# A change to a kernel

A Trainium2 kernel in Tile. Each change is traced through the code before it is run; then its result is given, and at the end why.

## The inputs

From the reference program:

~~~python
D_MODEL = 2048
BATCH = 1
SEQ = 512
DEPTH = 1
HEAD_DIM = 128
A_Q_HEADS = 8
A_KV_HEADS = 2
A_GROUP = A_Q_HEADS // A_KV_HEADS
WINDOW = 128
A_BLOCK = 128
B_HEADS = 8
GRID_W = 64
WIN_H = 8
WIN_W = 16
Q_COL_BLOCK = 16
K_COL_SPAN = Q_COL_BLOCK + WIN_W
D_FF = 5632
CONV_W = 3
ROPE_THETA = 10000.0
EPS = 1e-6
NEG = -1e30
A_Q_DIM = A_Q_HEADS * HEAD_DIM
A_KV_DIM = A_KV_HEADS * HEAD_DIM
B_DIM = B_HEADS * HEAD_DIM
IN_SPLITS = [A_Q_DIM, A_KV_DIM, A_KV_DIM, B_DIM, B_DIM, B_DIM, D_MODEL, D_MODEL]
IN_COLS = sum(IN_SPLITS)
kernel_name = "hybrid_window_gqa_natten_convglu"
_drawn_inputs = setup_inputs
def setup_inputs(seed: int = 0) -> dict:
    key = jax.random.key(seed)
    ks = jax.random.split(key, 20)
    f32 = jnp.float32
    def nrm(k, shape, scale):
        return jax.random.normal(k, shape, f32) * scale
    L = DEPTH
    return {
        "x": jax.random.normal(ks[0], (BATCH, SEQ, D_MODEL), f32),
        "norm_mix": 1.0 + nrm(ks[1], (L, D_MODEL), 0.02),
        "w_in": nrm(ks[2], (L, D_MODEL, IN_COLS), D_MODEL ** -0.5),
        "a_q_norm": 1.0 + nrm(ks[3], (L, HEAD_DIM), 0.02),
        "a_k_norm": 1.0 + nrm(ks[4], (L, HEAD_DIM), 0.02),
        "a_sink": nrm(ks[5], (L, A_Q_HEADS), 0.5),
        "b_q_norm": 1.0 + nrm(ks[6], (L, HEAD_DIM), 0.02),
        "b_k_norm": 1.0 + nrm(ks[7], (L, HEAD_DIM), 0.02),
        "b_rpb": nrm(ks[8], (L, B_HEADS, 2 * WIN_H - 1, 2 * WIN_W - 1), 0.1),
        "w_branch_a": nrm(ks[9], (L, A_Q_DIM, D_MODEL), A_Q_DIM ** -0.5),
        "w_branch_b": nrm(ks[10], (L, B_DIM, D_MODEL), B_DIM ** -0.5),
        "w_out": nrm(ks[11], (L, D_MODEL, D_MODEL), D_MODEL ** -0.5),
        "norm_ffn": 1.0 + nrm(ks[12], (L, D_MODEL), 0.02),
        "w_up": nrm(ks[13], (L, D_MODEL, 2 * D_FF), D_MODEL ** -0.5),
        "conv_w": nrm(ks[14], (L, CONV_W, 2 * D_FF), CONV_W ** -0.5),
        "conv_b": nrm(ks[15], (L, 2 * D_FF), 0.01),
        "w_down": nrm(ks[16], (L, D_FF, D_MODEL), D_FF ** -0.5),
    }
def setup_inputs(seed=0):
    import zlib
    import numpy as np
    out = dict(_drawn_inputs(seed))
    spreads = {}
    factors = {'norm_mix': 8.0,
     'a_q_norm': 8.0,
     'a_k_norm': 8.0,
     'a_sink': 8.0,
     'b_q_norm': 8.0,
     'b_k_norm': 8.0,
     'b_rpb': 6.726,
     'norm_ffn': 3.904,
     'conv_b': 7.769}
    for name, (base, spread) in spreads.items():
        noise = np.random.default_rng([zlib.crc32(name.encode()), seed]).standard_normal(out[name].shape)
        drawn = base * np.exp(spread * noise) if base else spread * noise
        out[name] = __import__('jax').numpy.asarray(drawn.astype(out[name].dtype))
    for name, factor in factors.items():
        out[name] = (out[name] * factor).astype(out[name].dtype)
    return out
~~~

## The kernel

This version passes the check below. Parts that the changes do not touch are left out, as marked.

~~~python
import math
from collections import deque
from contextlib import ExitStack
from functools import partial
import concourse.bass as bass
import concourse.tile as tile
from concourse import mybir
from concourse.masks import make_identity
from concourse._compat import with_exitstack
F32 = mybir.dt.float32
F32R = mybir.dt.float32r
AF = mybir.ActivationFunctionType
ALU = mybir.AluOpType
AX = mybir.AxisListType
PSUM = bass.MemoryType.PSUM
P = 128
D = 2048
S = 512
NT = S // P
KD = D // P
D_FF = 5632
HD = 128
EPS = 1e-6
ISQ = 1.0 / math.sqrt(HD)
KEPT = (("gffn", 16), ("conv_w", 264), ("conv_b", 88))
SMALLS = (("gqb", 1), ("gkb", 1), ("sink", 8), ("gqa", 128), ("gka", 128),
          ("cos", 256), ("sin", 256), ("mask_a", 384))
N_SLOTS, N_EXTRA, N_P, N_TR, N_QR, AHEAD = 56, 8, 8, 4, 7, 400
FILL, EDGE = 124, 120
FIRST_HEAD, BETWEEN_HEADS, AHEAD_OF_ROWS = 24, 9.5, 4
READY = (2, 4, 6, 9, 12, 15, 16, 16)
LOADS = 1, 2, 3, 5, 6, 7, 8, 9
SPLITS = 3, 4, 5, 7, 8, 9, 10, 11
AHEAD_OF_SPLITS = 5, 6, 7, 9, 10, 11, 12
C_QA, C_KVA, C_QB, C_KB, C_VB, C_GA, C_GB = 0, 1024, 1536, 2560, 3584, 4608, 6656
# ... lines 36 to 42 left out
):
    nc = tc.nc
    pool = lambda name, bufs, **kw: ctx.enter_context(tc.tile_pool(name=name, bufs=bufs, **kw))
# ... lines 46 to 48 left out
    big = pool("big", 1)
    pool("edge", 1, side="right").tile([P, EDGE], F32, tag="edge", name="edge")
    opened = {name: ExitStack() for name in ("inner", "loads", "rest")}
    def open_(stack, name, **kw):
        return opened[stack].enter_context(
            tc.tile_pool(name=name, bufs=1, reuse_waits="tile", **kw))
# ... lines 55 to 57 left out
    ffn["ahead"], ffn["limit"] = 1, -1
    extra = open_("loads", "extra", side="right")
    att = {}
    first_banks = pool("pmm", 4, space=PSUM)
    more_banks = open_("inner", "pmm1", space=PSUM)
    banks = {"mm": deque([first_banks] * 4 + [more_banks] * 4)}
    def slot(dt=F32):
        return big.tile([P, S], dt, tag="s", name="s", bufs=N_SLOTS)
    def sums_slot(j):
        if j >= N_EXTRA // 4:
            return slot(F32R)
        return extra.tile([P, S], F32R, tag="e", name="e", bufs=N_EXTRA)
    def scratch():
        return tmp["p"].tile([P, S], F32, tag="t", name="t", bufs=tmp["n"])
    def bank(tag):
        banks[tag].rotate(-1)
        bufs = 4 if tag == "mm" else N_TR
        return banks[tag][-1].tile([P, S], F32, tag=tag, name=tag, bufs=bufs)
    def dma(dst, src):
        tc.keep_in_program_order(nc.sync.dma_start(dst, src))
    def mm(o, l, r, start, stop):
        return nc.tensor.matmul(
            o, l, r, start=start, stop=stop, skip_group_check=True).ins
    gmix = const.tile([P, KD], F32, tag="gmix", name="gmix")
    dma(gmix, norm_mix)
    warm = const.tile([P, 1], F32, tag="warm", name="warm")
    nc.vector.memset(warm, 0.0)
    nc.scalar.activation(warm, warm, AF.Square)
    ident = const.tile([P, P], F32, tag="ident", name="ident")
    make_identity(nc, ident)
    mhalf = const.tile([P, 16], F32, tag="mhalf", name="mhalf")
    nc.gpsimd.memset(mhalf, -0.5)
    ones = const.tile([P, P], F32, tag="ones", name="ones")
    nc.gpsimd.memset(ones, 1.0)
    nsink = const.tile([P, 8], F32, tag="nsink", name="nsink")
    n_kept = sum(width for _, width in KEPT)
    smalls = const.tile([P, n_kept], F32, tag="smalls", name="smalls")
    fill.tile([P, FILL], F32, tag="fill", name="fill")
    part = {}
    def parts_of(held, names):
        at = 0
        for name, width in names:
            part[name] = held[:, at:at + width]
            at += width
    parts_of(smalls, KEPT)
    gffn, cb = part["gffn"], part["conv_b"]
    cw = part["conv_w"].rearrange("p (f w) -> p f w", w=3)
    def load_masks():
        masks = att["rows"].tile([P, 1184], F32, tag="masks", name="masks")
        dma(masks[:, :small_in.shape[1] - n_kept], small_in[:, n_kept:])
        parts_of(masks, SMALLS)
        for name in ("cos", "sin"):
            part[name] = part[name].rearrange("p (t f) -> p t f", t=NT)
        nc.vector.tensor_scalar(nsink, part["sink"], -1.0, None, op0=ALU.mult)
    steps, units, queue = [], [], deque()
    at = {"load": 0, "sums": 0, "prep": 0, "use": 0}
    keep = tc.keep_in_program_order
    def step(layout, w, cols, acts, evac, k0=0, nk=KD, before=None, pre=None, post=None):
        steps.append(partial(run_step, layout, nk, acts, evac, before, pre, post))
        for k in range(k0, k0 + nk, 2):
            rows = w[k * P:(k + 2) * P]
            units.append(Tiles(
                [rows[:, c:c + n].rearrange("(b p) n -> p b n", p=P) for c, n in cols], len(units)))
    def ready(phase, d):
        while at[phase] < len(units) and at[phase] <= min(at["use"] + d, ffn["limit"]):
            at[phase] += 1
            yield units[at[phase] - 1]
    def load_units(d):
        for u in ready("load", d):
            u.load()
    def prep_to(n, hooks=((), (), ()), **kw):
        for i in range(at["prep"], min(n, ffn["limit"]) + 1):
            load_units(i - at["use"])
            units[i].prep(*hooks, **kw)
            hooks = (), (), ()
            at["prep"] += 1
        run_all(*hooks)
    def run_all(*hooks):
        for works in hooks:
            for work in works:
                work()
    carried = []
    def advance(*between):
        hooks = [[*carried], [], []]
        carried.clear()
        for u in ready("sums", 2):
# ... lines 144 to 146 left out
            for place, op in zip((1, 2), ops):
                hooks[place].append(op)
            carried.extend(ops[2:])
        for place, op in enumerate(between):
            hooks[place].append(op)
        prep_to(at["use"] + 1, hooks)
        load_units(ffn["ahead"])
        make_early()
    def next_unit():
        u = units[at["use"]]
        at["use"] += 1
        return u
    def run_queued(n):
        with tc.high_priority(offset=AHEAD):
            for _ in range(min(n, len(queue))):
                queue.popleft()()
    timeline, clock = [], {"slot": 0}
    def plan(slot, work, *args):
        timeline.append((slot, len(timeline), partial(work, *args)))
    def run_planned(until):
        timeline.sort()
        with tc.high_priority(offset=AHEAD):
            while timeline and timeline[0][0] <= until:
                timeline.pop(0)[2]()
    def behind_unit():
        return tc.issue_after(last["pe"])
    def run_step(layout, nk, acts, evac, before, pre, post):
        if pre:
            pre()
        kpb, outs = 2, 4
        ps = [bank("mm") for _ in range(outs)]
        for kb in range(nk // kpb):
            if before:
                before(kb)
            u = next_unit()
            hi, lo = u.hi, u.lo
            advance()
            for o in range(outs):
                if timeline:
                    run_planned(clock["slot"])
                    clock["slot"] += 1
                for a in range(kpb):
                    k = kb * kpb + a
                    ah, al = acts[k]
                    c = slice(o * P, (o + 1) * P)
# ... lines 192 to 196 left out
                    mm(ps[o], lh, rl, False, False)
                    last["pe"] = mm(ps[o], ll, rh, False, k == nk - 1)
        for o in range(outs):
            evac(o, ps[o])
        if post:
            post()
    last = {}
    def split(src, alloc=slot, g=None):
        hi, lo = alloc(F32R), alloc(F32R)
        if g is None:
            nc.scalar.copy(hi, src)
            nc.vector.tensor_tensor(lo, src, hi.bitcast(F32), ALU.subtract)
        else:
            last["act"] = nc.scalar.activation(hi, src, AF.Copy, scale=g).ins
            last["dve"] = nc.vector.scalar_tensor_tensor(
                lo, src, g, hi.bitcast(F32), op0=ALU.mult, op1=ALU.subtract).ins
        return hi, lo
    def rs_from(ss, n, count, by, eps):
        nc.vector.tensor_scalar(ss, ss, by / count, eps, op0=ALU.mult, op1=ALU.add)
        nc.gpsimd.tensor_tensor(ss, ss, mhalf[:, :n], ALU.pow)
    def square_sum(name, k, src):
        if k == 0:
            sq = sums[name] = (
                slot() if name == "m" else tmp["p"].tile([P, S], F32, tag="sq", name="sq", bufs=1))
            nc.scalar.activation(sq, src, AF.Square)
        else:
            one = scratch()
            nc.scalar.activation(one, src, AF.Square)
            nc.vector.tensor_tensor(sums[name], sums[name], one, ALU.add)
    def row_factor(name):
        sq, b = sums[name], bank("tr" if "tr" in banks else "mm")
        for t in range(NT):
            with tc.issue_after(last["pe"]):
                nc.tensor.matmul(b[:, t:t + 1], sq[:, t * P:(t + 1) * P], ones[:, :1],
                                 start=True, stop=True)
        rs = const.tile([P, NT], F32, tag="rs" + name, name="rs")
        nc.vector.tensor_scalar(rs, b[:, :NT], 1.0 / D, EPS, op0=ALU.mult, op1=ALU.add)
        if name == "m":
            for by in (1, HD):
                rows["eps", by] = const.tile([P, NT], F32, tag=f"eps{by}", name="eps")
                nc.vector.tensor_scalar(rows["eps", by], rs, by * EPS, None, op0=ALU.mult)
        nc.gpsimd.tensor_tensor(rs, rs, mhalf[:, :NT], ALU.pow)
        def spread():
            for t in range(NT):
                dg = scratch()[:, :P]
                nc.vector.tensor_scalar(dg, ident, rs[:, t:t + 1], None, op0=ALU.mult)
                with tc.issue_after(last["pe"]):
                    nc.tensor.matmul(
                        b[:, t * P:(t + 1) * P], ones, dg, start=True, stop=True)
            row = const.tile([P, S], F32, tag="row", name="row")
            nc.scalar.copy(row, b)
            return rs, row
        return spread
    hT, h2T, rows, sums = [], [], {}, {}
    xt, squared, stage_ends = [], [], []
    def load_xT(n):
        for k in range(len(xt), len(xt) + n):
            if k == KD - 2:
                held["x"] = quad("u")
            xt.append(slot() if k < KD - 2 else held["x"][:, k % 2])
            dma(xt[k], x_t[k * P:(k + 1) * P])
    def first_loads():
        ffn["limit"] = stage_ends[0]
        load_xT(1)
        hT.append(split(xt[0], g=gmix[:, :1]))
        units[0].load(pieces=2)
        at["load"] = 1
        prep_to(0, pieces=2)
        load_xT(1)
        prep_to(1)
        load_xT(4)
    def split_hT(kb):
        done = len(hT)
        for k in range(done, READY[kb]):
            hT.append(split(xt[k], g=gmix[:, k:k + 1]))
        load_xT(min(READY[min(kb + 3, 7)] , KD) - len(xt))
        if kb == 5:
            dma(smalls, small_in[:, :n_kept])
            ffn["ahead"] = 4
        with tc.issue_after(last["act"]), tc.issue_after(last["dve"]):
            for k in range(len(squared), done):
                squared.append(square_sum("m", k, xt[k]))
        if kb == 7:
            rows["rs"], rows["m"] = row_factor("m")()
    def load_row(src):
        raw = att["rows"].tile([P, 4, HD], F32, tag="qr", name="qr", bufs=N_QR)
        dma(raw.rearrange("p h d -> p (h d)"), src)
        return raw
    def head_square(raw, nh, t, sums, by, eps):
        sq = scratch().rearrange("p (h d) -> p h d", d=HD)
        rs = sums[:, t, :nh]
        for h in range(nh):
            nc.scalar.activation(sq[:, h], raw[:, h], AF.Square, accum_out=rs[:, h:h + 1])
        rs_from(rs, nh, HD, by, eps)
    def head_norm(raw, nh, t, sums):
        nc.vector.tensor_tensor(
            raw[:, :nh], raw[:, :nh],
            sums[:, t, :nh].unsqueeze(2).to_broadcast([P, nh, HD]), ALU.mult)
    def rotary(raw, nh, g, t):
        nc.vector.tensor_tensor(
            raw[:, :nh], raw[:, :nh], g.unsqueeze(1).to_broadcast([P, nh, HD]), ALU.mult)
        r4 = raw.rearrange("p h (two f) -> p h two f", two=2)[:, :nh]
        a = scratch().rearrange("p (h two f) -> p h two f", two=2, f=HD // 2)[:, :nh]
        b = scratch().rearrange("p (h two f) -> p h two f", two=2, f=HD // 2)[:, :nh]
        cs = part["cos"][:, t].unsqueeze(1).unsqueeze(1).to_broadcast([P, nh, 2, HD // 2])
        sn = part["sin"][:, t].unsqueeze(1).unsqueeze(1).to_broadcast([P, nh, 2, HD // 2])
        nc.vector.tensor_tensor(a, r4, cs, ALU.mult)
        nc.vector.tensor_tensor(b, r4, sn, ALU.mult)
        nc.vector.tensor_tensor(r4[:, :, 0], a[:, :, 0], b[:, :, 1], ALU.subtract)
        nc.vector.tensor_tensor(r4[:, :, 1], a[:, :, 1], b[:, :, 0], ALU.add)
    def heads_T(tiles, h, g=None, grid=False):
        b = bank("tr")
        bv = b.rearrange("p (c r) -> p r c", r=8)
        for t in range(NT):
            o = bv[:, 2 * t:2 * t + 2] if grid else b[:, t * P:(t + 1) * P]
            with behind_unit():
                nc.tensor.transpose(o, tiles[t][:, h], ident)
        return split(b, g=g)
    class Rows:
        def __init__(self, src, nh, first, every, g=None, on_row=None, scaled=False):
            self.src, self.nh, self.g, self.on_row, self.scaled = src, nh, g, on_row, scaled
            self.tiles, self.loaded = [None] * NT, [None] * NT
            self.sums = small.tile([P, NT, 4], F32, tag="rq", name="rq", bufs=5)
            for t in range(NT):
                plan(first + every * t - AHEAD_OF_ROWS, self.load, t)
                plan(first + every * t, self.work, t)
        def load(self, t):
            self.loaded[t] = load_row(self.src[:, t])
        def work(self, t):
            raw, nh = self.loaded[t], self.nh
            if self.on_row:
                self.on_row(t, raw)
            by = HD if self.scaled else 1
            head_square(raw, nh, t, self.sums, by,
                        EPS if self.g is None else rows["eps", by][:, t:t + 1])
            if not self.scaled:
                head_norm(raw, nh, t, self.sums)
            if self.g is not None:
                rotary(raw, nh, part[self.g], t)
            self.tiles[t] = raw
    def split_rows(vh, vl, src, rs):
        nc.scalar.activation(vh, src, AF.Copy, scale=rs)
        nc.vector.scalar_tensor_tensor(
            vl, src, rs, vh.bitcast(F32), op0=ALU.mult, op1=ALU.subtract)
    dram = pool("dram", 1, space=bass.MemoryType.DRAM)
    out_a = [dram.tile([P, S], F32, name=f"out_a{h}") for h in range(8)]
    out_b = [dram.tile([P, S], F32, name=f"out_b{h}") for h in range(8)]
    raw_v = [dram.tile([P, 2, S], F32, name=f"raw_v{p}") for p in range(4)]
    raw_a = [dram.tile([P, NT, S], F32, name=f"raw_a{i}") for i in range(3)]
    raw_b = [dram.tile([P, NT, S], F32, name=f"raw_b{p}") for p in range(4)]
    def project_v(half, **kw):
        def evac(m, ps):
            if m % 2 == 0:
                held["v"] = quad("u")
            nc.scalar.copy(held["v"][:, m % 2], ps)
            if m % 2:
                nc.gpsimd.dma_start(raw_v[2 * half + m // 2], held["v"])
        step("f", w_in, [(C_VB + half * S, S)], hT, evac, **kw)
    def project_b(pair, **kw):
        def evac(t, ps):
            o = att["heads"].tile([P, S], F32, tag="o", name="o", bufs=2)
            nc.scalar.activation(o, ps, AF.Copy, scale=rows["rs"][:, t:t + 1])
            nc.scalar.dma_start(raw_b[pair][:, t], o)
        step("t", w_in, [(C_QB + pair * 256, 256), (C_KB + pair * 256, 256)], hT, evac,
             **kw)
    def heads_b(pair):
# ... lines 363 to 365 left out
        def load_v(h):
            held_v[h] = load_row(raw_v[pair][:, h])
        def head_v(h):
            vt = att["rows"].tile([P, S + 64], F32, tag="v", name="v", bufs=2)
            nc.vector.tensor_tensor(
                vt[:, :S].rearrange("p (c r) -> p c r", r=8),
                held_v[h].rearrange("p h d -> p (h d)").rearrange("p (r c) -> p c r", r=8),
                rows["m"].rearrange("p (r c) -> p c r", r=8), ALU.mult)
            nc.scalar.copy(vt[:, S:], vt[:, :64])
            held_v[h] = vt
        def head_v_T(h):
            b = bank("tr")
            for i in range(4):
                k0 = (S - 64, 64, 192, 320)[i]
                with behind_unit():
                    nc.tensor.transpose(
                        b[:, i * P:(i + 1) * P], held_v[h][:, k0:k0 + P], ident)
            v[h] = split(b)
        def head(dst, i, h, g):
            dst[i] = heads_T(r.tiles, h, part[g], grid=True)
        for i in range(2):
            at_v = first + (-10, -2)[i]
# ... lines 388 to 393 left out
    def heads_a():
        vh, vl = [], []
        def row_v(t, raw):
            if t % 2 == 0:
                vh.append(slot(F32R))
                vl.append(slot(F32R))
            half = slice((t % 2) * 256, (t % 2) * 256 + 256)
            split_rows(vh[-1][:, half], vl[-1][:, half],
                       raw[:, 2:].rearrange("p h d -> p (h d)"), rows["rs"][:, t:t + 1])
        def head(r, dst, h):
            dst[h] = heads_T(r.tiles, h)
        kv, k = Rows(raw_a[0], 2, 0, 2, "gka", on_row=row_v), [None] * 2
        for h in range(2):
            plan(12 + 2 * h, head, kv, k, h)
        for half in range(2):
            first = FIRST_HEAD + BETWEEN_HEADS * 4 * half
            r = Rows(raw_a[1 + half], 4, (7, 40)[half], (2, 3)[half], "gqa", scaled=True)
            q = [None] * 4
            for i in range(4):
                plan(first - 5 + 3 * i, head, r, q, i)
                head_a(half * 4 + i, first + BETWEEN_HEADS * i, q, k, (vh, vl), r.sums, i)
    BANDS = tuple(
        (max(0, j - 1) * P, (min(4, j + 2) - max(0, j - 1)) * P, 0, S, 0) for j in range(4))
    WINDOWS = (0, 256, 0, 192, 64), (64, 256, 0, S, 0), (192, 256, 0, S, 0), (256, 256, 64, S, 0)
    BAND_CHUNKS = tuple(
        (max(0, i - 1), 1, [i * P - BANDS[j][0] for j in range(max(0, i - 1), min(4, i + 2))])
        for i in range(4))
    WINDOW_CHUNKS = (0, 3, (0, P)), (0, 1, (P, 0)), (1, 1, (P, 0)), (2, 1, (P, 0))
    BAND_GROUPS, WINDOW_GROUPS = ((0, 3), (1,), (2,)), ((0, 1), (2, 3))
    class Head:
        def __init__(self, dst, at, q, k, v_at, add_bias, spans, chunks, groups, sink=None, grid=False):
            self.dst, self.q, self.k, self.v_at, self.add_bias = dst, q, k, v_at, add_bias
            self.spans, self.chunks, self.groups = spans, chunks, groups
            self.sink, self.grid, self.p, self.live, self.b = sink, grid, [], [], {}
            for n in range(2):
                plan(at + 1.5 * n, self.scores, 2 * n)
            at += BETWEEN_HEADS + 0.75
            for n in range(len(groups)):
                plan(at + 2.5 * n, self.turn, n)
                plan(at + 2.5 * n + 4, self.values, n)
        def small(self, name):
            return small.tile([P, 4], F32, tag=name, name=name)
        def scores(self, first):
# ... lines 437 to 439 left out
            for j in (first, first + 1):
# ... lines 441 to 444 left out
                kh, kl = k[0][:, k0:k0 + n], k[1][:, k0:k0 + n]
                with behind_unit():
                    mm(b[:, :n], qh, kh, True, False)
                    mm(b[:, :n], qh, kl, False, False)
                    mm(b[:, :n], ql, kh, False, True)
                s = att["p"].tile([P, 384], F32, tag="p", name="p", bufs=N_P)
                p = s[:, place:place + end - start]
                self.add_bias(j, k0 + start, end - start, b[:, start:end], p)
                nc.vector.tensor_reduce(self.nm[:, j:j + 1], p, AX.X, ALU.max, negate=True)
                if end - start < n:
                    gap = (0, place) if place else (end - start, n)
                    nc.gpsimd.memset(s[:, gap[0]:gap[1]], 0.0)
                self.p.append(s)
                self.live.append(p)
            nm, two = self.nm, slice(first, first + 2)
            if self.sink is not None:
# ... lines 461 to 476 left out
        def turn(self, n):
# ... lines 478 to 485 left out
            ph, pl = (
                att["heads"].tile([P, S], F32R, tag=tag, name=tag, bufs=2) for tag in ("ph", "pl"))
# ... lines 488 to 490 left out
        def values(self, n):
# ... lines 492 to 507 left out
            res = att["heads"].tile([P, S], F32, tag="o", name="o", bufs=2)
# ... lines 509 to 514 left out
    def head_b(h, at, q, k, v, i):
        held_bias = {}
        def load_bias():
            held_bias["b"] = att["heads"].tile([P, 640], F32, tag="bias", name="bias", bufs=2)
            dma(held_bias["b"], bias_b[:, h * 640:(h + 1) * 640])
        def add_bias(j, k0, n, ps, s):
            off = (0, 192, 192, 448)[j]
            nc.vector.scalar_tensor_tensor(
                s, ps, ISQ, held_bias["b"][:, off:off + n], op0=ALU.mult, op1=ALU.add)
# ... lines 524 to 527 left out
    def head_a(h, at, q, k, v, scale, i):
        g = h // 4
        def add_bias(j, k0, n, ps, s):
            off = k0 - j * P + P
            nc.vector.scalar_tensor_tensor(
                s, ps, scale[:, j, i:i + 1], part["mask_a"][:, off:off + n],
                op0=ALU.mult, op1=ALU.add)
        def v_at(kt):
            c = (kt % 2) * 256 + g * P
            return v[0][kt // 2][:, c:c + P], v[1][kt // 2][:, c:c + P]
        Head(out_a[h], at, lambda: q[i], lambda: k[g], v_at, add_bias,
             BANDS, BAND_CHUNKS, BAND_GROUPS, sink=h)
    early, fetched, added, windows = deque(), deque(), deque(), []
    class Product:
        def __init__(self, w, first, kept, turn):
            self.w, self.first, self.turn = w, first, turn
            self.kept = dram.tile([P, 4, 256], F32, name=f"sums{first}") if kept else None
            self.made = False
        def load(self):
            f = self.f = load_tile()
            dma(f[:, 0:2], self.w[:, 1])
            if self.made:
                dma(f[:, 2], self.w[:, 0, 0])
                dma(f[:, 3:], self.kept)
            else:
                dma(f[:, 2:4], self.w[:, 0])
        def sums(self):
            if self.made:
                return []
            f = self.f
            add = lambda *args: keep(nc.vector.tensor_tensor(*args, ALU.add))
            return [
                lambda: add(f[:, 4:2:-1], f[:, 1:3],
                            f[:, 3].unsqueeze(1).to_broadcast([P, 2, 256])),
                lambda: add(f[:, 6], f[:, 3], f[:, 1]),
                lambda: add(f[:, 5], f[:, 6], f[:, 0])]
        def fetch(self):
            if "q" in ffn:
                x = quad("uo"[len(early) % 2]).rearrange("p b (h n) -> p b h n", h=2)
                self.early = x[:, 0], x[:, 1]
            else:
                self.early = [slot().rearrange("p (h n) -> p h n", h=2) for _ in range(2)]
            for b, x in enumerate(self.early):
                keep(nc.gpsimd.dma_start(x, self.w[:, b]))
        def add(self):
            a, b = self.early
            add = lambda *args: keep(nc.vector.tensor_tensor(*args, ALU.add))
            add(a[:, 0], a[:, 0], a[:, 1])
            add(a[:, 1], a[:, 1], b[:, 1])
            add(b[:, 1], a[:, 0], b[:, 1])
            add(b[:, 0], b[:, 1], b[:, 0])
        def store(self):
            for i, o in enumerate(self.early):
                keep(nc.scalar.dma_start(self.kept[:, 2 * i:2 * i + 2], o))
            self.made = True
        def prep(self, *hooks):
            forms = []
            for b, (tag, n) in enumerate((("a", 4), ("b", 3))):
                run_all(hooks[b])
                at = 28 if self.turn and b else 16
                hi, lo = (
                    ffn[tag].tile(
# ... lines 590 to 599 left out
    def load_tile():
        return ffn["f"].tile(
            [P, ffn["width"], 256], F32, tag="f", name="f", bufs=ffn["bufs"])
    def make_early():
        u, wide = at["use"], "q" in ffn
        while added and u - added[0][1] >= 1 + wide:
            added.popleft()[0].store()
        if fetched and u - fetched[0][1] >= 2:
            e = fetched.popleft()[0]
            e.add()
            added.append((e, u))
        if early and any(a <= u < b - 4 and u % n for a, b, n in windows):
            early[0].fetch()
            fetched.append((early.popleft(), u))
    def quad(tag):
        return ffn["q"].tile([P, 2, S], F32, tag=tag, name=tag, bufs=2)
    def form_sums(src):
        y = src.rearrange("p j (t n) -> p (j t) n", t=2)
        one, two = (scratch().rearrange("p (t n) -> p t n", t=2) for _ in range(2))
        t = one[:, 0], one[:, 1], two[:, 0], two[:, 1]
        keep(nc.vector.tensor_tensor(
            one, y[:, 3::-3], y[:, 1].unsqueeze(1).to_broadcast([P, 2, 256]), ALU.subtract))
        keep(nc.vector.tensor_tensor(t[2], t[0], y[:, 0], ALU.add))
        keep(nc.vector.tensor_tensor(t[3], t[2], y[:, 2], ALU.subtract))
        return y, one, two
    def forms(src):
        y, one, two = form_sums(src)
        all_ = y[:, 0], y[:, 2], two[:, 1], one[:, 1], one[:, 0], two[:, 0], y[:, 3]
        res = [slot(F32R) for _ in all_]
        for i in (0, 1, 6, 4, 3, 5, 2):
            v, o = all_[i], res[i]
            nc.scalar.copy(o[:, :256], v)
            nc.vector.tensor_tensor(o[:, 256:], v, o[:, :256].bitcast(F32), ALU.subtract)
        return [(o[:, :256], o[:, 256:]) for o in res]
    def products(w, pairs, acts, evac, before=None, after=None, kept=(), total=None, layout="f"):
        n = len(pairs)
        def run():
            ps = []
            for i in range(n):
                if before:
                    before(i)
                u = next_unit()
                for f in (0, 1, 2, 3, 5, 6, 4) if i == n - 1 else range(7):
                    if i == 0:
                        ps.append(bank("mm"))
                    (wh, wl), (ah, al) = u.parts[f], acts[i][f]
                    for m in range(2):
# ... lines 647 to 651 left out
                        mm(o, lh, rl, False, False)
                        last["pe"] = mm(o, ll, rh, False, i == n - 1 and m == 1)
                advance(*(combine(ps, evac, total) if i == n - 1 else ()))
                run_queued(1)
                if after:
                    after(i)
        steps.append(run)
        for i in range(n):
            u = Product(w[pairs[i]], len(units), i in kept, i == 0)
            units.append(u)
            if i in kept:
                early.append(u)
    class Tiles:
        at = 0, 32
        def __init__(self, w, first):
            self.w, self.first = w, first
        def load(self, pieces=1):
            self.f = load_tile()[:, :4]
            view, c = self.f.rearrange("p (b c) n -> p b (c n)", b=2), 0
            for w in self.w:
                n = w.shape[-1]
                for b in range(pieces):
                    b = slice(b, 2 if pieces == 1 else b + 1)
                    dma(view[:, b, c:c + n], w[:, b])
                c += n
        def sums(self):
            return []
        def prep(self, *hooks, pieces=1):
            hi, lo = (
                ffn["a"].tile(
                    [P, 1024 + 32], F32R, tag=f"{half}a{self.first % 2}",
                    name="w" + half, bufs=1)[:, o:o + 1024].rearrange(
                        "p (f n) -> p f n", f=4)
                for half, o in zip("hl", self.at))
            n = 4 // pieces
            for c in range(0, 4, n):
# ... lines 688 to 693 left out
    class TilesByHalves(Tiles):
        at = 16, 16
    def tiles_by_halves(w, pairs, acts, evac, before=None, after=None):
        n = len(pairs)
        def run():
            ps = [bank("mm") for _ in range(4)]
            for i in range(n):
                if before:
                    before(i)
                u = next_unit()
                y = [acts[i][j] for j in (0, 7, 1, 6)]
                for m in range(4):
                    c = slice(m * P, (m + 1) * P)
                    for b in range(2):
                        first, last = i == b == 0, i == n - 1 and b == 1
                        wh, wl = u.hi[:, b, c], u.lo[:, b, c]
                        for t in range(2):
                            o, (ah, al) = ps[m][:, t * 256:(t + 1) * 256], y[2 * b + t]
                            mm(o, wh, ah, first and t == 0, False)
                            mm(o, wh, al, False, False)
                            mm(o, wl, ah, False, last and t == 1)
                advance()
                run_queued(1)
                if after:
                    after(i)
            evac(ps)
        steps.append(run)
        for i in range(n):
            units.append(TilesByHalves([w[pairs[i]]], len(units)))
    def combine(ps, evac, total=None):
        q1, q2, q4, q5, q7, q6, q3 = [p.rearrange("p (m n) -> p m n", m=2) for p in ps]
        v = lambda: scratch().rearrange("p (m n) -> p m n", m=2)
        top, low, p1, v2 = quad("u"), quad("u"), v(), v()
        left, right = slice(0, 256), slice(256, 512)
        add = lambda *args: keep(nc.vector.tensor_tensor(*args))
        four = low[:, :, right] if total is None else v()
        def one():
            keep(nc.scalar.copy(p1, q1))
            add(top[:, :, left], q2, p1, ALU.add)
            keep(nc.scalar.copy(four, q5))
            if total is None:
                keep(nc.scalar.copy(low[:, :, left], q4))
            else:
                a, b = total
                add(low[:, :, left], q4, b[:, :, left], ALU.subtract)
                add(top[:, :, left], top[:, :, left], a[:, :, left], ALU.add)
                add(low[:, :, right], four, b[:, :, right], ALU.subtract)
                add(four, four, a[:, :, right], ALU.add)
        def two():
            add(v2, p1, q6, ALU.subtract)
            add(p1, v2, four, ALU.add)
            add(top[:, :, right], q3, p1, ALU.add)
            if total is not None:
                evac(0, top)
            keep(nc.vector.scalar_tensor_tensor(
                v2, q7, -1.0, v2, op0=ALU.mult, op1=ALU.subtract))
        def three():
            both = low.rearrange("p m (t n) -> p m t n", t=2)
            for m in (slice(0, 2),) if total is None else (slice(0, 1), slice(1, 2)):
                add(both[:, m], v2[:, m].unsqueeze(2).to_broadcast([P, m.stop - m.start, 2, 256]),
                    both[:, m], ALU.subtract)
            evac(top, low) if total is None else evac(1, low)
        return one, two, three
    def begin_rows():
        opened["loads"].close()
        ffn["f"], ffn["bufs"], ffn["width"] = open_("rest", "f2", side="right"), 3, 4
        ffn["ahead"], ffn["limit"] = 3, stage_ends[1]
        att["tmp"] = open_("rest", "tmp2", side="right")
        att["rows"] = open_("rest", "rows", side="right")
        load_masks()
        prep_to(at["use"] + 1)
        load_units(2)
        heads_a()
        for pair in range(4):
            heads_b(pair)
        run_planned(-1)
    def begin_attention():
        opened["inner"].close()
        del ffn["q"], ffn["b"]
        tmp["p"], tmp["n"] = att["tmp"], 4
        att["heads"] = open_("rest", "heads", side="right")
        att["p"] = open_("rest", "p", side="right")
        banks["mm"] = deque([first_banks])
        banks["tr"] = deque([open_("rest", "ptr", space=PSUM)])
    def end_attention():
        run_planned(math.inf)
        opened["rest"].close()
        again = lambda name, **kw: ctx.enter_context(
            tc.tile_pool(name=name, bufs=1, reuse_waits="tile", **kw))
        ffn["f"], ffn["bufs"], ffn["width"] = again("f3", side="right"), 4, 7
        ffn["ahead"], ffn["limit"] = 4, len(units) - 1
        ffn["q"] = again("q3", side="right")
        ffn["b"] = again("wb3")
        tmp["p"], tmp["n"] = again("tmp3", side="right"), 3
        del banks["tr"]
        banks["mm"] = deque([first_banks] * 4 + [again("pmm3", space=PSUM)] * 4)
        load_units(2)
    ra, merged, oa, ob, hf, held = {}, [None] * KD, [], [], [], {}
    gate_a, gate_b = (
        [dram.tile([P, 2, S], F32, name=f"gate_{n}{j}") for j in range(KD // 2)] for n in "ab")
    def form_h(j):
        a, b = xt[2 * j], xt[2 * j + 1]
        for i, x in enumerate((a, b)):
            keep(nc.scalar.activation(x, x, AF.Copy, scale=gmix[:, 2 * j + i:2 * j + i + 1]))
        left, right = slice(0, 256), slice(256, 512)
        add = lambda *args: keep(nc.vector.tensor_tensor(*args))
        add(b[:, right], b[:, right], a[:, right], ALU.subtract)
        add(a[:, right], a[:, left], a[:, right], ALU.subtract)
        add(a[:, left], a[:, left], b[:, right], ALU.add)
        add(b[:, left], a[:, left], b[:, left], ALU.subtract)
        highs, lows = ((sums_slot(j), sums_slot(j)) for _ in range(2))
        for hi, lo, x in zip(highs, lows, (a, b)):
            keep(nc.scalar.copy(hi, x))
            add(lo, x, hi.bitcast(F32), ALU.subtract)
        half = lambda k, c: (hT[2 * j + k][0][:, c], hT[2 * j + k][1][:, c])
        both = lambda i, c: (highs[i][:, c], lows[i][:, c])
        hf.append([half(0, left), half(1, left), both(1, left), both(0, right),
                   both(1, right), both(0, left), half(1, right)])
    def load_parts(src):
        hi, lo = slot(F32R), slot(F32R)
        dma(lo.bitcast(F32), src)
        return hi, lo
    def split_parts(hi, lo):
        raw = lo.bitcast(F32)
        nc.scalar.copy(hi, raw)
        nc.vector.tensor_tensor(lo, raw, hi.bitcast(F32), ALU.subtract)
    def gate_products(blk, **kw):
        dst, c = (gate_a, gate_b)[blk // 4], C_GA + blk * 512
        def evac(*halves):
            def row_factor_on(u):
                keep(nc.vector.tensor_tensor(
                    u, u, rows["m"].unsqueeze(1).to_broadcast([P, 2, S]), ALU.mult))
            def store():
                for i, u in enumerate(halves):
                    keep(nc.scalar.activation(u, u, AF.Sigmoid))
                    nc.gpsimd.dma_start(dst[2 * (blk % 4) + i], u)
            queue.extend((wait, wait, partial(row_factor_on, halves[0]),
                          partial(row_factor_on, halves[1]), store))
        products(columns(c), range(KD // 2), hf, evac, **kw)
    def columns(c):
        return w_in[:, c:c + 512].rearrange("(d b p) (h n) -> d p b h n", b=2, p=P, h=2)
    def row_products(i, c, **kw):
        def evac(*halves):
            for h, u in enumerate(halves):
                dst = raw_a[i][:, :, h * 256:(h + 1) * 256].rearrange("p (t m) n -> p m t n", m=2)
                src = u.rearrange("p m (t n) -> p m t n", t=2)
                for m in range(2):
                    nc.gpsimd.dma_start(dst[:, m], src[:, m])
        products(columns(c), range(KD // 2), hf, evac, layout="t", **kw)
    def parts_behind(src, dst, first):
        def before(kb):
            n = 2 * (kb - first)
            if 0 <= n < 8:
                dst.extend(load_parts(o) for o in src[n:n + 2])
            for parts in dst[max(0, n - 2):max(0, n)]:
                split_parts(*parts)
        return before
    def branch_a(blk):
        def before(kb):
            if kb == 1:
                for m in range(4 * blk, 4 * blk + 4):
                    ra[m] = slot()
                    nc.gpsimd.dma_start(ra[m], gate_a[m // 2][:, m % 2])
            if blk == 3 and kb == 2:
                end_attention()
            if blk == 3:
                parts_behind(out_b, ob, 0)(kb)
        def evac(o, ps):
            m = 4 * blk + o
            nc.vector.tensor_tensor(ra[m], ps, ra[m], ALU.mult)
        step("f", w_branch_a, [(blk * 512, 512)], oa, evac, nk=8, before=before)
    def branch_b(blk):
        def before(kb):
            if blk == 0:
                parts_behind(out_b, ob, 0)(kb + 4)
            if kb == 1:
                for j in range(2):
                    held[j] = quad("a")
                    nc.gpsimd.dma_start(held[j], gate_b[2 * blk + j])
        def evac(o, ps):
            m = 4 * blk + o
            s, r = held[o // 2][:, o % 2], ra[m]
            nc.vector.tensor_tensor(s, ps, s, ALU.mult)
            nc.vector.tensor_tensor(r, r, s, ALU.add)
            merged[m] = split(r)
        step("f", w_branch_b, [(blk * 512, 512)], ob, evac, nk=8, before=before)
    project_v(0, pre=first_loads, before=split_hT)
    project_v(1, before=form_h)
    for blk in range(8):
        gate_products(blk)
    for i, c in enumerate((C_KVA, C_QA, C_QA + 512)):
        row_products(i, c, after=(
            lambda u: begin_rows() if u == 7 else None) if i == 2 else None)
    stage_ends.append(len(units) - 1)
    windows.append((len(units) + 1, len(units) + 44, 2))
    for pair in range(4):
        project_b(pair, pre=begin_attention if pair == 0 else None,
                  before=parts_behind(out_a, oa, 2) if pair == 3 else None)
    for blk in range(4):
        branch_a(blk)
    stage_ends.append(len(units) - 2)
    windows.append((len(units) - 2, len(units) + 48, 3))
    for blk in range(4):
        branch_b(blk)
    x2, h2, scaled = [None] * KD, {}, {}
    total = [dram.tile([P, 2, S], F32, name=f"total{j}") for j in range(KD // 2)]
    def scale_pair(j):
        scaled[j] = quad("a")
        for i in range(2):
            m = 2 * j + i
            nc.scalar.activation(scaled[j][:, i], x2[m], AF.Copy, scale=gffn[:, m:m + 1])
    def form_pair(j):
        if j not in scaled:
            scale_pair(j)
        h2[j] = forms(scaled.pop(j))
    def project_out(n):
        def pre():
            for m in range(4 * n, 4 * n + 4):
                x2[m] = slot()
                dma(x2[m], x_t[m * P:(m + 1) * P])
        def before(kb):
            if n == 1 and kb in (2, 5):
                form_pair(0 if kb == 2 else 1)
            if n == 2 and kb == 3:
                scale_pair(2)
                scale_pair(3)
            if n == 3 and kb in (2, 4, 6):
                form_pair({2: 2, 4: 3, 6: 4}[kb])
        def evac(o, ps):
            m = 4 * n + o
            nc.vector.tensor_tensor(x2[m], ps, x2[m], ALU.add)
            nc.gpsimd.dma_start(total[m // 2][:, m % 2], x2[m])
            square_sum("f", m, x2[m])
        step("f", w_out, [(n * 512, 512)], merged, evac, pre=pre, before=before)
    for n in range(4):
        project_out(n)
    pairs_ff = D_FF // 256
    act = [dram.tile([P, 8, 256], F32, name=f"act{j}") for j in range(pairs_ff)]
    def scale(u):
        keep(nc.vector.tensor_tensor(
            u, u, rows["f"].unsqueeze(1).to_broadcast([P, 2, S]), ALU.mult))
    class Conv:
        def __init__(self, u, idx):
            self.u, self.idx = u, idx
        def middle(self):
            u, self.o, first = self.u, quad("o"), quad("a")
            for m in range(2):
                i = self.idx + m
                keep(nc.scalar.activation(
                    self.o[:, m], u[:, m], AF.Identity, bias=cb[:, i:i + 1], scale=cw[:, i, 1:2]))
                keep(nc.scalar.activation(first[:, m], u[:, m], AF.Copy, scale=cw[:, i, 0:1]))
            keep(nc.gpsimd.dma_start(
                self.o[:, :, 1:], first[:, :, :S - 1], accum_op=ALU.add))
        def last(self):
            third = quad("a")
            for m in range(2):
                keep(nc.scalar.activation(
                    third[:, m], self.u[:, m], AF.Copy, scale=cw[:, self.idx + m, 2:3]))
            keep(nc.gpsimd.dma_start(
                self.o[:, :, :S - 1], third[:, :, 1:], accum_op=ALU.add))
# ... lines 954 to 957 left out
    FORM_OF = 0, 7, 1, 6, 4, 3, 5, 2
    VALUES, SUMS = (0, 2), (4, 6)
    def load_act(part, n, blocks=None):
        if 0 <= n < len(parts[part]):
            if n == len(acts[part]):
                acts[part].append(([None] * 8, deque()))
            for b in blocks or (2, 4, 6, 0):
                o = slot(F32R)
                c = slice(0, 512) if b or not part else slice(256, 512)
                dma(o[:, c].bitcast(F32), act[parts[part][n]][:, b:b + (c.stop - c.start) // 256])
                acts[part][n][1].append((b, o, c))
    def split_act(part, n, count=4):
        if 0 <= n < len(parts[part]):
            forms, raws = acts[part][n]
            for _ in range(count):
# ... lines 973 to 975 left out
                else:
                    hi = slot(F32R)
                keep(nc.scalar.copy(hi, lo[:, c].bitcast(F32)))
                keep(nc.vector.tensor_tensor(
# ... lines 980 to 983 left out
    def up(s):
        def evac(gate, val):
            g, v = Conv(gate, 2 * s), Conv(val, 44 + 2 * s)
            made = []
            def silu():
                keep(nc.scalar.activation(g.o, g.o, AF.Silu))
            def out_part():
                keep(nc.vector.tensor_tensor(v.o, g.o, v.o, ALU.mult))
                made.extend(form_sums(v.o))
            def store():
                y, one, two = made
                for o, x in ((0, y), (4, one), (6, two)):
                    keep(nc.scalar.dma_start(act[s][:, o:o + x.shape[1]], x))
            one, two, three = (unfinished.popleft() for _ in range(3))
            queue.extend((
                wait, lambda: (one(), scale(gate)), two,
                lambda: (three(), g.middle(), scale(val)), v.middle, wait, g.last, v.last))
            unfinished.extend((silu, out_part, store))
        def before(i):
            if s == 0 and i in (0, 2, 4):
                form_pair(5 + i // 2)
            if s == 0 and i == 4:
                rows["f"] = row_factor("f")
            if s == 0 and i == 7:
                rows["f"] = rows["f"]()[1]
            if s == pairs_ff - 1:
                load_act(0, i - 1, VALUES)
        def after(i):
            if s == pairs_ff - 1:
                split_act(0, i - 6, 2)
        view = w_up.rearrange("(d b p) (h n) -> d p b h n", b=2, p=P, h=2)
        products(view[:, :, :, :, s * 256:(s + 1) * 256], range(KD // 2), h2, evac,
                 before=before, after=after,
                 kept={0: range(8), pairs_ff - 1: (2, 3, 7)}.get(s, (2,)))
    def down(n, *run):
        part, pairs, held = run[0], [j for p in run for j in parts[p]], []
        class forms_at:
            def __getitem__(self, i):
                k = len(parts[part])
                return acts[run[i // k]][i % k][0] if len(run) > 1 and i < k else (
                    acts[run[-1]][i - (len(pairs) - len(parts[run[-1]]))][0])
        def before(i):
            if n == part == 0:
                load_act(0, i, SUMS)
# ... lines 1028 to 1033 left out
            if run[-1] == 2 and i == len(pairs) - 4:
                for j in range(2):
                    held.append(quad("ao"[j]))
                    dma(held[j], total[2 * n + j])
        def after(i):
            if n == part == 0:
                if i < 5:
                    split_act(0, i + 2, 2)
                split_act(0, i - 2, 2)
            elif part == 0 and n == 1 and i in (1, 2):
                split_act(0, i + 4, 2)
            elif len(run) > 1 and i in SPLITS:
                split_act(run[1], SPLITS.index(i))
        def evac(*results):
            for j, r in enumerate(results):
                nc.gpsimd.dma_start(total[2 * n + j], r, accum_op=ALU.add)
        def evac_total(j, r):
            for m in range(2):
                queue = (nc.sync, nc.scalar)[m] if n == 3 else nc.gpsimd
                row = (4 * n + 2 * j + m) * P
                queue.dma_start(out[row:row + P], r[:, m])
        def evac_plain(ps):
            res = quad("u"), quad("u")
            for m in range(4):
                keep(nc.scalar.copy(res[m // 2][:, m % 2], ps[m]))
            evac(*res)
# ... lines 1060 to 1074 left out
def kernel(**inputs):
# ... lines 1076 to 1082 left out
    half = HD // 2
# ... lines 1084 to 1089 left out
    def col_mask(j, k0, n):
        qc = 16 * j + np.arange(P)[:, None] // 8
        kc = k0 + np.arange(n)[None, :]
        cs = np.clip(qc - 8, 0, 48)
        return (kc >= cs) & (kc < cs + 16)
# ... lines 1095 to 1123 left out
    args = [nc.dram_tensor(n, v.shape, mybir.dt.from_np(v.dtype), kind="ExternalInput").ap()
            for n, v in arrays.items()]
    args.append(nc.dram_tensor("out_x", (D, S), F32, kind="ExternalOutput").ap())
# ... lines 1127 to 1131 left out
~~~

## The check

Each version is built for the chip and then run in the instruction-level simulator with its race detector on. The run must end, and the outputs must be finite and agree with the reference within bounds. A version can fail by a data race, a semaphore race, a deadlock, NaN or inf, wrong values, a read of memory that it has not written, or a refusal by the build. The simulator fills memory that was never written with NaN and refuses most reads of bytes that still belong to an earlier tile. Tile gives a tile its slot at its first write; tiles of one tag take their slots in the order in which the code first writes them, while other ready work may be reordered; a deadlock over slots is found when the kernel is built.

## Change 1, to the kernel above

~~~diff
--- before.py
+++ after.py
@@ -237,12 +237,12 @@
                 nc.vector.tensor_scalar(rows["eps", by], rs, by * EPS, None, op0=ALU.mult)
         nc.gpsimd.tensor_tensor(rs, rs, mhalf[:, :NT], ALU.pow)
         def spread():
+            diagonal = scratch()
             for t in range(NT):
-                dg = scratch()[:, :P]
-                nc.vector.tensor_scalar(dg, ident, rs[:, t:t + 1], None, op0=ALU.mult)
-                with tc.issue_after(last["pe"]):
-                    nc.tensor.matmul(
-                        b[:, t * P:(t + 1) * P], ones, dg, start=True, stop=True)
+                d = diagonal[:, t * P:(t + 1) * P]
+                nc.vector.tensor_scalar(d, ident, rs[:, t:t + 1], None, op0=ALU.mult)
+            with tc.issue_after(last["pe"]):
+                nc.tensor.matmul(b, ones, diagonal, start=True, stop=True)
             row = const.tile([P, S], F32, tag="row", name="row")
             nc.scalar.copy(row, b)
             return rs, row
@@ -251,9 +251,7 @@
     xt, squared, stage_ends = [], [], []
     def load_xT(n):
         for k in range(len(xt), len(xt) + n):
-            if k == KD - 2:
-                held["x"] = quad("u")
-            xt.append(slot() if k < KD - 2 else held["x"][:, k % 2])
+            xt.append(slot() if k < KD - 2 else scratch())
             dma(xt[k], x_t[k * P:(k + 1) * P])
     def first_loads():
         ffn["limit"] = stage_ends[0]
@@ -276,8 +274,6 @@
         with tc.issue_after(last["act"]), tc.issue_after(last["dve"]):
             for k in range(len(squared), done):
                 squared.append(square_sum("m", k, xt[k]))
-        if kb == 7:
-            rows["rs"], rows["m"] = row_factor("m")()
     def load_row(src):
         raw = att["rows"].tile([P, 4, HD], F32, tag="qr", name="qr", bufs=N_QR)
         dma(raw.rearrange("p h d -> p (h d)"), src)
@@ -788,9 +784,15 @@
         del banks["tr"]
         banks["mm"] = deque([first_banks] * 4 + [again("pmm3", space=PSUM)] * 4)
         load_units(2)
-    ra, merged, oa, ob, hf, held = {}, [None] * KD, [], [], [], {}
+    ra, merged, oa, ob, hf, held = {}, [None] * KD, [], [], {}, {}
     gate_a, gate_b = (
         [dram.tile([P, 2, S], F32, name=f"gate_{n}{j}") for j in range(KD // 2)] for n in "ab")
+    def before_gates(kb):
+        if kb == 1:
+            rows["m"] = row_factor("m")
+        if kb == 3:
+            rows["rs"], rows["m"] = rows["m"]()
+        form_h(kb)
     def form_h(j):
         a, b = xt[2 * j], xt[2 * j + 1]
         for i, x in enumerate((a, b)):
@@ -807,7 +809,7 @@
             add(lo, x, hi.bitcast(F32), ALU.subtract)
         half = lambda k, c: (hT[2 * j + k][0][:, c], hT[2 * j + k][1][:, c])
         both = lambda i, c: (highs[i][:, c], lows[i][:, c])
-        hf.append([half(0, left), half(1, left), both(1, left), both(0, right),
+        hf[j] = ([half(0, left), half(1, left), both(1, left), both(0, right),
                    both(1, right), both(0, left), half(1, right)])
     def load_parts(src):
         hi, lo = slot(F32R), slot(F32R)
@@ -878,7 +880,7 @@
             merged[m] = split(r)
         step("f", w_branch_b, [(blk * 512, 512)], ob, evac, nk=8, before=before)
     project_v(0, pre=first_loads, before=split_hT)
-    project_v(1, before=form_h)
+    project_v(1, before=before_gates)
     for blk in range(8):
         gate_products(blk)
     for i, c in enumerate((C_KVA, C_QA, C_QA + 512)):
~~~

### Trace

1. The diff, hunk by hunk.
 - `spread`: one full `scratch()` tile `diagonal` [128, 512] replaces four `dg` tiles. Four `tensor_scalar` writes go into 128-column parts of it, and one 512-column matmul writes `b`.
 - `load_xT`: `xt[14]` and `xt[15]` move from a `quad("u")` tile (tag "u", 2 buffers) to two `scratch()` tiles (tag "t", `tmp["n"]` buffers).
 - `split_hT`: the row factor call at `kb == 7` goes.
 - `hf` becomes a dict. A new `before_gates` runs `row_factor("m")` at kb 1, its spread at kb 3, and `form_h(kb)` each time.
 - `form_h`: `hf[j] = ([...])` replaces the append.
 - `project_v(1)` takes `before=before_gates`.

2. `spread`, shapes. Are all bytes of `diagonal` written before the matmul reads them? For t = 0, 1, 2, 3, `d` covers columns 0:128, 128:256, 256:384 and 384:512, which make up all 512. `ident` is [128, 128] and so is each `d`. The matmul has `ones` [128, 128] stationary and `diagonal` [128, 512] moving, both fp32 in SBUF. The output is 512 fp32, or 2048 bytes, exactly one bank. The Trainium skill gives a moving maximum of 128×512 for all dtypes and one bank per matmul (its TensorE page), so the operand is legal. Column t*128+p sums one nonzero, `rs[p, t]`, as before.

3. `spread`, bank `b`. Columns 0 to 3 first hold the four sums from `sq[:, t*P:(t+1)*P]` against `ones[:, :1]`. `nc.vector.tensor_scalar(rs, b[:, :NT], ...)` reads them, then `rs` goes through the GpSimd power. The big matmul depends on `diagonal`, which depends on `rs`, so the read of `b` is finished by then. `start=True` clears the bits of the bank and overwrites, so no stale sum is added. `nc.scalar.copy(row, b)` follows as a tracked dependency. Closed.

4. Are the squares complete when `row_factor("m")` runs? In `split_hT`, `done` is `len(hT)` before the splits of that trip. kb 0: `first_loads` left one, so square 0. kb 1: done 2, square 1. kb 3: done 6, squares 4 and 5. kb 6: done 15, squares up to 14. kb 7: done 16, square 15. All sixteen are written before `project_v(1)` begins. `form_h(0)` and `form_h(1)` overwrite `xt[0..3]` in place, but their squares are earlier in program order, and the tracked write-after-read holds them back. The factor reads only `sums["m"]`, a big-pool slot. Closed.

5. Names. At kb 1 `rows["m"]` holds the function `spread`. At kb 3 the right side `rows["m"]()` is evaluated first, and then both names get tensors. Does anything read `rows["m"]` or `rows["rs"]` between? `project_v`'s `evac` only copies `ps`. `row_factor_on` is built by the gates, `split_rows` and `project_b` come later still, and `rows["eps", by]` is set at kb 1 and first read by planned work after `begin_rows`. No early reader.

6. `hf`. `products` receives the object and indexes `acts[i][f]` with i = 0..7 when the step runs. `form_h(0..7)` fills keys 0..7 in `project_v(1)`, which runs earlier. The brackets around the list make no tuple, since no comma follows inside. No printed line uses a list method on `hf`.

7. PSUM banks. With F for `first_banks` and M for `more_banks`, `rotate(-1)` gives `project_v(0)` FFFF. Formerly the factor took M and `project_v(1)` took MMMF. Now `project_v(1)` takes MMMM and the factor takes F. Both consume nine tiles, so the gates begin at the same rotation. The factor's F tile is the fifth in a pool of four, so it waits for a copy out of `project_v(0)`. Does that copy wait on the factor? It is `nc.scalar.copy(held["v"][:, m % 2], ps)`; it needs a "u" tile and the matmuls of `project_v(0)`, neither of which depends on the factor. No cycle.

8. Tag "u". Formerly `held["x"]` occupied one buffer until `form_h(7)`. Now tiles v0 and v2 of each projection have both. Each is released by its store to `raw_v`. This only loosens the tag.

9. Tag "t" during the loads. `load_xT` reaches 6 in `first_loads`, 9 at kb 0, 12 at kb 1, 15 at kb 2 and 16 at kb 3. So first writes of "t" run: square 1, `xt[14]`, squares 2 and 3, `xt[15]`, squares 4, 5 and on. Can the DMA of `xt[15]` block itself through the in-order sync queue? It may need the slot of square 2 or 3. Those need `xt[2]` and `xt[3]`, and through `last["act"]` and `last["dve"]` the splits up to `xt[5]`, all loaded in `first_loads`. They do not need a later DMA.

10. Tag "t" while both tiles are held. `xt[14]` and `xt[15]` live until `form_h(7)`, which must follow squares 14 and 15. Squares 4 to 15 need a third slot, one at a time, each released by its add; the same one serves `diagonal` at kb 3. With three or more buffers and slots taken as they come free, everything proceeds. With two, square 4 would wait for `form_h(7)`, which waits for square 14: a deadlock. The value of `tmp["n"]` in this phase is in lines 55 to 57, left out, so the number cannot be read. Printed later values are 4 in `begin_attention` and 3 in `end_attention`.

11. Is a count of two suggested anywhere? `combine` in the gates has `total` None and takes only p1 and v2, so two would suffice for the earlier code. By size, the last phase adds "u", "o" and "a" quads (24 KiB) plus three "t" and one "sq" (8 KiB). In the first phase printed users are "u" (8 KiB) and the extra sums (16 KiB), again 24 KiB, with no "sq" in use. Room of that size would hold four "t" tiles. This is an indication only; the full total cannot be formed.

12. Must slots rotate strictly? The earlier code held `held["x"]` in a two-buffer tag while v0 and v2 were written. A tile takes its slot at its first write from the free ones, so a long-lived tile need not stop the others. The gates' p1 and v2 come after `form_h(7)`, whose operations are all kept in order.

13. `spread` for "f" runs at i = 7 of `up(0)` with three "t" buffers. `diagonal` is released by its single matmul before `combine` needs p1 and v2, and the `forms` scratches of i = 4 depend on nothing of it. Its bank `b` is held from i = 4 to i = 7, unchanged by the diff.

14. Weighing. The arithmetic, names, bank rotation and squares all close. The riskiest new access is the DMA `dma(xt[k], ...)` into two long-held scratch tiles; it is closed by `one = scratch()` needing only one more slot at a time, provided the unseen buffer count is at least three. Nothing printed shows a fault, so the forecast is that the version passes, with a slot deadlock as the remaining risk.

Verdict before the run: it passes the check (chance of passing: 77 in 100).

### Result

The version passed the check.

## Why change 1 passed

A near version deadlocked:

~~~text
DeadlockException: Deadlock detected!
Tile f_1122 (needed by I-1123, InstDMACopy from kernel.py::77) is waiting for a slot of tag 'f' (without tag= or offset=, a tile's tag is its name) of pool 'f1' (bufs=4); all of that tag's slots are held by f_1027, f_876, f_923, f_975.
[cut]
~~~

From that version to this one:

~~~diff
--- before.py
+++ after.py
@@ -238,10 +238,10 @@
         nc.gpsimd.tensor_tensor(rs, rs, mhalf[:, :NT], ALU.pow)
         def spread():
+            diagonal = scratch()
             for t in range(NT):
-                dg = scratch()[:, :P]
-                nc.vector.tensor_scalar(dg, ident, rs[:, t:t + 1], None, op0=ALU.mult)
-                with tc.issue_after(last["pe"]):
-                    nc.tensor.matmul(
-                        b[:, t * P:(t + 1) * P], ones, dg, start=True, stop=True)
+                d = diagonal[:, t * P:(t + 1) * P]
+                nc.vector.tensor_scalar(d, ident, rs[:, t:t + 1], None, op0=ALU.mult)
+            with tc.issue_after(last["pe"]):
+                nc.tensor.matmul(b, ones, diagonal, start=True, stop=True)
             row = const.tile([P, S], F32, tag="row", name="row")
             nc.scalar.copy(row, b)
@@ -252,7 +252,5 @@
     def load_xT(n):
         for k in range(len(xt), len(xt) + n):
-            if k == KD - 2:
-                held["x"] = quad("u")
-            xt.append(slot() if k < KD - 2 else held["x"][:, k % 2])
+            xt.append(slot() if k < KD - 2 else scratch())
             dma(xt[k], x_t[k * P:(k + 1) * P])
     def first_loads():
@@ -795,5 +793,5 @@
         if kb == 3:
             rows["rs"], rows["m"] = rows["m"]()
-        form_h((kb - 1) % 8)
+        form_h(kb)
     def form_h(j):
         a, b = xt[2 * j], xt[2 * j + 1]
~~~

The version holds because `form_h(kb)` forms pair 7 last. Tag "s" has `N_SLOTS` = 56. `hT` keeps 32 of them, since the gates, the row products and `project_b` still read it. `form_h` takes four sums slots for each j from 2 to 7, which is 24, so the total is exactly 56.

In order, 52 are held before `form_h(7)`. Its sources `xt[14]` and `xt[15]` are scratch tiles, so its four new tiles reach 56. The square-sum slot is released after `row_factor("m")` at kb 1.

The near version called `form_h((kb - 1) % 8)`, so pair 6 came last. By then 32 + 20 slots plus `xt[12]` and `xt[13]` make 54. The first hi and lo make 56, and `xt[12]` is then released, leaving 55. The second hi makes 56, and the second lo needs a 57th slot while it still reads `xt[13]`.

That operation never runs. Likely the weight preparation behind it on the same engines stops too, so f_876, f_923, f_975 and f_1027 are never released and f_1122 waits. The message names only tag 'f'; the "s" shortage comes from counting the code.

On a chip. No chip run of this version is shown, and a pass in the simulator leaves that open.

The trace in hindsight. The forecast was right. The trace closed names, squares, bank rotation and the bank-wide matmul correctly, but it never counted tag "s", where the total is exactly 56 and the order of `form_h` decides. Step 10 took the risk to be tag "t". It rested on left-out lines for `tmp["n"]`, and step 11 added only an indication from sizes. The pass settles that doubt: the build found enough "t" buffers for two long-held tiles plus the squares and `diagonal`. It also settles step 7's question about the factor's bank. Step 3's ordering of the column sums, the read and the full-bank matmul stands on the code's data dependencies.

To carry over. When a change reorders work that takes pool slots and releases its sources only at the end, count the tag's held slots after each call in the new order, including the last call's peak before its source is released.
